# A change to a kernel

A Trainium2 kernel in Tile. Each change is traced through the code before it is run; then its result is given, and at the end why.

## The inputs

From the reference program:

~~~python
D_MODEL = 1024
BATCH = 1
SEQ = 1024
DEPTH = 1
DEC_BATCH = 8
DEC_SEQ = 8
PAST_LEN = 2048
PAGE_SIZE = 128
N_HEADS = 8
Q_LORA = 384
KV_LORA = 256
NOPE_DIM = 128
ROPE_DIM = 64
V_DIM = D_MODEL // N_HEADS
D_CONV = D_MODEL
CONV_W = 3
D_FF = 4 * D_MODEL
Q_BLOCK = 128
ROPE_THETA = 10000.0
EPS = 1e-6
ATTN_SCALE = (NOPE_DIM + ROPE_DIM) ** -0.5
IN_SPLITS = (Q_LORA, Q_LORA + KV_LORA, Q_LORA + KV_LORA + ROPE_DIM,
             Q_LORA + KV_LORA + ROPE_DIM + D_CONV,
             Q_LORA + KV_LORA + ROPE_DIM + 2 * D_CONV,
             Q_LORA + KV_LORA + ROPE_DIM + 3 * D_CONV)
D_IN = Q_LORA + KV_LORA + ROPE_DIM + 3 * D_CONV + 2 * D_MODEL
kernel_name = "hybrid_mla_shortconv_adaln_decoder_step"
_drawn_inputs = setup_inputs
def setup_inputs(seed: int = 0) -> dict:
    key = jax.random.key(seed)
    ks = jax.random.split(key, 24)
    n_pages = PAST_LEN // PAGE_SIZE
    n_used = DEC_BATCH * n_pages
    n_pool = (n_used * 5) // 4
    f32 = jnp.float32
    nrm = lambda k, s, sc: jax.random.normal(k, s, f32) * sc
    page_table = jax.random.permutation(ks[0], n_pool)[:n_used].reshape(DEC_BATCH, n_pages).astype(jnp.int32)
    return {
        "x_prompt": nrm(ks[1], (BATCH, SEQ, D_MODEL), 1.0),
        "x_sample": nrm(ks[2], (DEC_BATCH, DEC_SEQ, D_MODEL), 1.0),
        "cache_ckv": nrm(ks[3], (DEPTH, n_pool, PAGE_SIZE, KV_LORA), 1.0),
        "cache_krope": nrm(ks[4], (DEPTH, n_pool, PAGE_SIZE, ROPE_DIM), 1.0),
        "state_conv": nrm(ks[5], (DEPTH, DEC_BATCH, CONV_W - 1, D_CONV), 0.5),
        "page_table": page_table,
        "c_prompt": nrm(ks[6], (BATCH, D_MODEL), 1.0),
        "c_sample": nrm(ks[7], (DEC_BATCH, D_MODEL), 1.0),
        "w_ada": nrm(ks[8], (DEPTH, D_MODEL, 6 * D_MODEL), 0.5 * D_MODEL ** -0.5),
        "b_ada": nrm(ks[9], (DEPTH, 6 * D_MODEL), 0.02),
        "g_attn": 1.0 + nrm(ks[10], (DEPTH, D_MODEL), 0.02),
        "w_in": nrm(ks[11], (DEPTH, D_MODEL, D_IN), D_MODEL ** -0.5),
        "g_q": 1.0 + nrm(ks[12], (DEPTH, Q_LORA), 0.02),
        "w_q_b": nrm(ks[13], (DEPTH, Q_LORA, N_HEADS * (NOPE_DIM + ROPE_DIM)), Q_LORA ** -0.5),
        "g_kv": 1.0 + nrm(ks[14], (DEPTH, KV_LORA), 0.02),
        "w_kv_b": nrm(ks[15], (DEPTH, KV_LORA, N_HEADS * (NOPE_DIM + V_DIM)), KV_LORA ** -0.5),
        "conv_w": nrm(ks[16], (DEPTH, CONV_W, D_CONV), CONV_W ** -0.5),
        "w_o": nrm(ks[17], (DEPTH, D_MODEL, D_MODEL), D_MODEL ** -0.5),
        "g_mlp": 1.0 + nrm(ks[18], (DEPTH, D_MODEL), 0.02),
        "w_1": nrm(ks[19], (DEPTH, D_MODEL, D_FF), D_MODEL ** -0.5),
        "w_2": nrm(ks[20], (DEPTH, D_FF, D_MODEL), D_FF ** -0.5),
        "g_final": 1.0 + nrm(ks[21], (D_MODEL,), 0.02),
    }
def setup_inputs(seed=0):
    import zlib
    import numpy as np
    out = dict(_drawn_inputs(seed))
    spreads = {}
    factors = {'cache_ckv': 8.0,
     'cache_krope': 8.0,
     'g_q': 8.0,
     'w_q_b': 3.474,
     'g_kv': 2.911,
     'g_mlp': 6.673,
     'g_final': 7.713,
     'state_conv': 2.679}
    for name, (base, spread) in spreads.items():
        noise = np.random.default_rng([zlib.crc32(name.encode()), seed]).standard_normal(out[name].shape)
        drawn = base * np.exp(spread * noise) if base else spread * noise
        out[name] = __import__('jax').numpy.asarray(drawn.astype(out[name].dtype))
    for name, factor in factors.items():
        out[name] = (out[name] * factor).astype(out[name].dtype)
    return out
~~~

## The kernel

This version passes the check below. Parts that the changes do not touch are left out, as marked.

~~~python
from contextlib import ExitStack
import concourse.bass as bass
import concourse.tile as tile
from concourse import mybir
from concourse._compat import with_exitstack
from concourse.masks import make_identity
F32 = mybir.dt.float32
F32R = mybir.dt.float32r
I32 = mybir.dt.int32
AF = mybir.ActivationFunctionType
ALU = mybir.AluOpType
AX = mybir.AxisListType
PSUM = bass.MemoryType.PSUM
DRAM = bass.MemoryType.DRAM
P = 128
D = 1024
KT = D // P
TP = 1024
NSEQ = 8
NTOK = 8
# ... lines 21 to 29 stand in the diff
FF = 4096
NPG = 16
PAST = 2048
NEWK = PAST + NS
EPS = 1e-6
SCALE = (128 + 64) ** -0.5
PG = 2
BK, BV = 3, 3
NB = 13
RQ, RD = 2.5, 3.8
C_GA, C_GM, C_GF, C_GQ, C_GKV, C_CW, C_BADA = 0, 8, 16, 24, 27, 29, 53
NCV = 101
@with_exitstack
def hybrid_step(ctx, tc, xT, cT, wada, cvec, win, wqbs, wqn, wqr, wuk, wuv, wukT, wo, w1, w2,
# ... lines 44 to 46 left out
    def pool(**k):
        if k.get("space") != DRAM:
            k["reuse_waits"] = "tile"
        return tc.tile_pool(**k)
    def scope():
        return ctx.enter_context(ExitStack())
    const = ctx.enter_context(pool(name="const", bufs=1))
    dram = ctx.enter_context(pool(name="dram", bufs=1, space=DRAM))
    def bc(ap, n):
        return ap.unsqueeze(len(ap.shape)).broadcast_to(list(ap.shape) + [n])
    def f(ap):
        return ap.bitcast(F32)
    def split(h, l, src, eng=None):
        nc.scalar.copy(h, src)
        (eng or nc.vector).tensor_tensor(l, src, f(h), ALU.subtract)
    def seqs(ap):
        return ap.rearrange("p (b t) -> p b t", t=NTOK)
    cv = const.tile([P, NCV], F32, name="cv")
    pcc = scope()
# ... lines 66 to 72 left out
    nc.vector.memset(f(ones), 1.0)
    epsq = const.tile([P, 1], F32, name="epsq")
    nc.vector.memset(epsq, EPS)
    mod = const.tile([P, 24, 2, 10], F32, name="mod")
    cl = cc.tile([P, KT, 64], F32R, name="cl")
    A1 = cc.tile([P, KT, 10], F32, name="A1")
    A2 = const.tile([P, KT, 10], F32, name="A2")
    ga_d = dram.tile([NH, P, T], F32, name="ga_d")
    gbc_d = dram.tile([NH, P, T], F32, name="gbc_d")
    qa_d = dram.tile([P, 3, TP], F32, name="qa_d")
# ... lines 83 to 89 stand in the diff
        h = wp.tile([P, 1024], F32R, name="wh", tag="wh")
        l = wp.tile([P, 1024], F32R, name="wl", tag="wl")
        split(h[:, :n], l[:, :n], raw[:, :n], eng)
        return h, l
    def ones_sum(ps, ssum, wk, n):
        sh = wk.tile([P, 364], F32R, name="ssh", tag="ssh")
        sl = wk.tile([P, 364], F32R, name="ssl", tag="ssl")
        split(sh[:, :n], sl[:, :n], ssum)
        nc.tensor.matmul(ps[:, :n], ones, sh[:, :n], start=True, stop=False)
        nc.tensor.matmul(ps[:, :n], ones, sl[:, :n], start=False, stop=True)
    def rsqrt(r, ps, wk, n, C):
        y = wk.tile([P, 364], F32, name="rsy", tag="rsy")
        t = wk.tile([P, 364], F32, name="rst", tag="rst")
        nc.scalar.activation(y[:, :n], ps[:, :n], AF.Ln, bias=epsq, scale=1.0 / C)
        nc.scalar.activation(y[:, :n], y[:, :n], AF.Exp, scale=-0.5)
        nc.scalar.activation(t[:, :n], y[:, :n], AF.Square)
        nc.vector.scalar_tensor_tensor(t[:, :n], ps[:, :n], C * EPS, t[:, :n], ALU.add, ALU.mult)
        nc.vector.tensor_scalar(t[:, :n], t[:, :n], -0.5 / C, 1.5, ALU.mult, ALU.add)
        nc.vector.tensor_tensor(r, y[:, :n], t[:, :n], ALU.mult)
    def ada_load(wp, blk, eng=None):
        hs = []
        for q in range(2):
            h, l = load_w(wp, wada[blk, :, q * 1024:(q + 1) * 1024], 1024, eng if q else None)
            hs.append((h.rearrange("p (k n) -> p k n", k=4), l.rearrange("p (k n) -> p k n", k=4)))
        return hs
    def ada_mm(wk, mm, hs):
        ps = mm()
# ... lines 117 to 123 left out
        lo = wk.tile([10, 256], F32, name="adl", tag="adl", bufs=1)
        md = wk.tile([10, 256], F32, name="adm", tag="adm", bufs=1)
        nc.scalar.copy(lo, ps[32:42, :256])
        nc.vector.tensor_tensor(md, ps[0:10, :256], lo, ALU.add)
        return md
    def ada_fin(mm, blk, md):
# ... lines 130 to 132 left out
        b = cv[:, C_BADA + 2 * blk:C_BADA + 2 * blk + 2]
        nc.vector.tensor_tensor(mod[:, blk], pt[:, :20].rearrange("p (s c) -> p s c", s=2), bc(b, 10), ALU.add)
    def mod_split(uh, ul, x, r, A, B, c0, n, t, wk, pl=False):
        e = min(c0 + n, TP) - c0
        w = t[:, :e]
        nc.vector.scalar_tensor_tensor(w, x[:, :e], A[:, 0:1], r[:, :e], ALU.mult, ALU.mult)
        if pl:
            nc.scalar.activation(w, w, AF.Identity, bias=B[:, 0:1])
            split(uh[:, :e], ul[:, :e], w, nc.gpsimd)
        else:
            nc.scalar.activation(uh[:, :e], w, AF.Identity, bias=B[:, 0:1])
            nc.vector.scalar_tensor_tensor(ul[:, :e], w, B[:, 0:1], f(uh[:, :e]), ALU.add, ALU.subtract)
        if c0 + n > TP:
            s = wk.tile([P, NS], F32, name="mss", tag="mss")
            tt = nc.gpsimd.tensor_tensor
            tt(s, x[:, e:n], r[:, e:n], ALU.mult)
            tt(seqs(s), seqs(s), bc(A[:, 1:9], NTOK), ALU.mult)
            tt(seqs(s), seqs(s), bc(B[:, 1:9], NTOK), ALU.add)
            nc.scalar.copy(uh[:, e:n], s)
            tt(ul[:, e:n], s, f(uh[:, e:n]), ALU.subtract)
    uh, ul = [], []
    def ch_of(t, c0, n):
        return t[c0] if isinstance(t, dict) else t[:, c0:c0 + n]
    def mmk(ps, n, w, c0, k):
        a, b = w[0][:, k * P:(k + 1) * P], w[1][:, k * P:(k + 1) * P]
        h, l = ch_of(uh[k], c0, n), ch_of(ul[k], c0, n)
# ... lines 159 to 161 left out
    def mm24(ps, n, w, c0):
        for k in range(KT):
            mmk(ps, n, w, c0, k)
    pb = scope()
    upool = pb.enter_context(pool(name="upool", bufs=1))
    for k in range(KT):
        uh.append(upool.tile([P, T], F32R, name=f"uh{k}"))
        ul.append(upool.tile([P, T], F32R, name=f"ul{k}"))
    psm = pb.enter_context(pool(name="psm", bufs=4, space=PSUM))
    psx = pb.enter_context(pool(name="psx", bufs=1, space=PSUM, side="right"))
    wp = pb.enter_context(pool(name="wp", bufs=3))
    wk = pb.enter_context(pool(name="wk", bufs=2))
    gw = pb.enter_context(pool(name="gw", bufs=1))
    pdc = scope()
    dc = pdc.enter_context(pool(name="dc", bufs=1, side="right"))
# ... lines 177 to 184 left out
    convs = wk.tile([P, NH, 9, 2], F32, name="convs", bufs=1)
# ... lines 186 to 196 left out
    ssum = gw.tile([P, T], F32, name="ssum", tag="bz")
# ... lines 198 to 208 left out
    def half(i):
        if i < 14:
            hl = hls[i % 3]
        else:
            hl = hls[0] if i == 14 else [gw.tile([P, 1024], F32R, name="w15", tag=t) for t in ("vb", "bz")]
# ... lines 214 to 217 left out
    def rms_cols(dst, pt, wk, parts, n, C):
        st = list(range(0, n - P, P)) + [n - P]
# ... lines 220 to 226 left out
        nc.scalar.activation(r, r, AF.Exp, scale=-0.5)
# ... lines 228 to 237 left out
    nc.scalar.activation(sg, cin, AF.Exp, scale=-1.0)
# ... lines 239 to 246 left out
    sq = gw.tile([P, T], F32, name="sq", tag="vb")
# ... lines 248 to 262 left out
        ps = aux(("S", "tp")[k % 2])
# ... lines 264 to 274 left out
        for w, acc in zip(wq, accs):
# ... lines 276 to 286 left out
        for c0, n in CH:
# ... lines 288 to 294 left out
    def low_tile(kind, j, w, acc=None):
# ... lines 296 to 299 left out
        for ci, (c0, n) in enumerate(CH):
# ... lines 301 to 306 left out
            else:
                sq = wka.tile([P, 364], F32, name="lsq", tag="lsq")
# ... lines 309 to 324 left out
    for c0, n in CH:
        ps = mm()
# ... lines 327 to 354 left out
    st = wk.tile([P, NH, NSEQ, 2], F32, name="st", bufs=1)
# ... lines 356 to 369 left out
    def queries():
# ... lines 371 to 385 left out
        cs = rs[:, 0].unsqueeze(1).broadcast_to([64, NH, 32])
# ... lines 387 to 389 left out
        tt = nc.gpsimd.tensor_tensor
# ... lines 391 to 399 left out
        def put(dst, ps):
            src = ps.rearrange("p (h j s t) -> p s j h t", h=NH, s=2, t=NTOK)
# ... lines 402 to 414 left out
        pl = [aux("o"), aux("o2")]
# ... lines 416 to 440 left out
    def load_k(j, s, g):
        raw = ds.tile([P, PG, 384], F32, name="kraw", tag="kraw", bufs=BK)
# ... lines 443 to 450 left out
    def load_v(j, s, g):
        raw = ds.tile([P, PG, CL], F32, name="nraw", tag="nraw", bufs=BV)
# ... lines 453 to 470 left out
    def decode():
# ... lines 472 to 480 left out
        def p_t(Pp, g):
# ... lines 482 to 485 left out
            PT = ds.tile([P, PG, 4, 64], F32R, name="PT", tag="PT", bufs=2)
            src = pt[:, :PG * P].rearrange("p (g s n) -> p g s n", g=PG, s=2)
# ... lines 488 to 492 left out
        for j in range(4):
# ... lines 494 to 520 left out
            src = pt[:64, :P].rearrange("p (s n) -> p s n", s=2)
# ... lines 522 to 529 left out
            for g in range(NG_):
                PT = PTn
# ... lines 532 to 551 left out
            for c in range(2):
                src = pt[:, c * P:(c + 1) * P].rearrange("p (s h t) -> p h s t", s=2, h=NH)
# ... lines 554 to 573 left out
    NV = TP + 2 + NSEQ * (NTOK + 2)
    NZ = NV - 2
    def tail(c0, n):
        return min(c0 + n, TP) - c0
    def gate_tile(hd, i, w, sh):
        if i == 0:
            sh["vb"] = gw.tile([P, NV], F32, name="vb", tag="vb")
            sh["z"] = gw.tile([P, NV], F32, name="z", tag="z")
            sh["cg"] = gw.tile([P, T], F32, name="cg", tag="cg")
# ... lines 583 to 587 left out
        if i == 2:
            sh["bz"] = gw.tile([P, T], F32, name="bz", tag="bz")
        bz = sh.get("bz")
        for c0, n in CH:
# ... lines 592 to 617 left out
    def dense(first):
# ... lines 619 to 624 left out
        nxt, pend, sh = first, None, {}
        for p, (hd, i) in enumerate(items):
# ... lines 627 to 633 left out
            else:
                if i == 0:
                    sh = {}
# ... lines 637 to 644 left out
        for _ in side:
# ... lines 646 to 661 left out
    def load_s(src, n, tag, bufs):
        raw = wpc.tile([P, 512], F32, name="raw", tag="raw", bufs=2)[:, :n]
# ... lines 664 to 673 left out
    def load_t(pl, src, j):
        h = pl.tile([P, TP], F32R, name=f"lh{j}")
        l = pl.tile([P, TP], F32R, name=f"ll{j}")
        for a in (slice(0, 512), slice(512, 1024)):
            raw = wpc.tile([P, 512], F32, name="raw", tag="raw", bufs=2)
# ... lines 679 to 696 left out
    for _ in dn:
# ... lines 698 to 721 left out
    HB = 512
# ... lines 723 to 730 left out
    def u_rope(hp, c0):
# ... lines 732 to 734 left out
        ps = mmc() if hp else psS.tile([P, 2, 512], F32, name="S", tag="S")[:, 0]
# ... lines 736 to 738 left out
        cs = slice(c0, c0 + HB)
        nc.scalar.copy(stk[0][:64, cs], q[:64])
        nc.vector.tensor_tensor(stk[0][64:, cs], q[:64], f(stk[0][:64, cs]), ALU.subtract)
        nc.scalar.copy(stk[1][64:, cs], q[64:])
        nc.vector.tensor_tensor(stk[1][:64, cs], q[64:], f(stk[1][64:, cs]), ALU.subtract)
    def u_v(hp, kb2):
        vh, vl = vs[hp, kb2] = [wc.tile([P, 2, 256], F32R, name=x_, tag=x_, bufs=6) for x_ in ("vh", "vl")]
        wvh, wvl = w_p[hp][1]
        ps = mmc()
        for u in range(2):
            ks = slice((2 * kb2 + u) * P, (2 * kb2 + u + 1) * P)
            i = 0
            for c in range(2):
                w = slice(c * 256, c * 256 + 256)
# ... lines 753 to 756 left out
        split(vh.rearrange("p a n -> p (a n)"), vl.rearrange("p a n -> p (a n)"), ps)
    def tpc():
        return psm2.tile([P, 4, P], F32, name="tp", tag="tp")
    def u_qk(hd, which, c0):
        if (which, c0) == (0, 0):
            qk[hd] = [wc.tile([P, TP], F32R, name=x_, tag=x_) for x_ in ("qh", "ql", "kh", "kl")]
        h, l = qk[hd][2 * which:2 * which + 2]
        ps = mmc() if hd or which == 0 else tpc().rearrange("p a n -> p (a n)")
        if which == 0:
# ... lines 766 to 768 left out
        cs = slice(c0, c0 + HB)
        split(h[:, cs], l[:, cs], ps)
# ... lines 771 to 774 left out
    def s_tile(hd, i):
# ... lines 776 to 780 left out
        q_ = slice(i * P, (i + 1) * P)
        S = psS.tile([P, 2, 512], F32, name="S", tag="S")
        for e in reversed(range(ne)):
            cs = slice(e * w, (e + 1) * w)
            o = S[:, e, :w]
            nc.tensor.matmul(o, qh[:, q_], kh[:, cs], start=True, stop=False)
            nc.tensor.matmul(o, qh[:, q_], kl[:, cs], start=False, stop=False)
            nc.tensor.matmul(o, ql[:, q_], kh[:, cs], start=False, stop=False)
            nc.tensor.matmul(o, stk[:, q_], khh[:, cs], start=False, stop=False)
            nc.tensor.matmul(o, stk[:, q_], kll[:, cs], start=False, stop=True)
        dg = S[:, ne - 1, w - P:w]
        nc.vector.tensor_tensor(dg, dg, tri, ALU.add)
# ... lines 793 to 796 left out
        Pt = wc.tile([P, TP], F32, name="Pt", tag="Pt", bufs=3)
        sm = wc.tile([P, 1], F32, name="sm", tag="sm", bufs=3)
        nc.scalar.activation(Pt[:, :n].rearrange("p (e w) -> p e w", e=ne), sv, AF.Exp,
                             bias=mx, scale=SCALE, accum_out=sm)
        rc = wc.tile([P, 1], F32, name="rc", tag="rc", bufs=3)
        nc.vector.reciprocal(rc, sm)
        nc.scalar.mul(Pt[:, :n], Pt[:, :n], rc)
        return Pt
    def t_tile(i, Pt, PT):
        u = i % 2
        for b0 in range(0, i + 1, 4):
            nb = min(4, i + 1 - b0)
            if b0 // 4 >= len(PT):
                PT.append([wc.tile([P, 4, 256], F32R, name=x_, tag=x_, bufs=3) for x_ in ("PTh", "PTl")])
# ... lines 811 to 814 left out
            dst = slice(u * P, (u + 1) * P)
            split(h[:, :nb, dst], l[:, :nb, dst], tp[:, :nb])
    def av(hd, m, PT):
        cs = slice(m * 256, (m + 1) * 256)
        ga = wc.tile([P, 256], F32, name="ga", tag="ga")
        gb = wc.tile([P, 256], F32, name="gb", tag="gb", bufs=1)
        nc.sync.dma_start(ga, ga_d[hd, :, cs])
        nc.sync.dma_start(gb, gbc_d[hd, :, cs])
        v_ = slice((hd % 2) * P, (hd % 2) * P + P)
        o = mmc()
        nk = 2 * m + 2
        for b in range(nk):
            c0 = 0 if b < nk - 1 else P
            h, l = (t[:, b % 4, c0:] for t in PT[b // 4])
            vh, vl = (t[:, b % 2, v_] for t in vs[hd // 2, b // 2])
            nc.tensor.matmul(o[:, c0:256], vh, h, start=(b == 0), stop=False)
            nc.tensor.matmul(o[:, c0:256], vl, h, start=False, stop=False)
            nc.tensor.matmul(o[:, c0:256], vh, l, start=False, stop=(b == nk - 1))
# ... lines 833 to 840 stand in the diff
    first = units_pair(0)
# ... lines 842 to 860 stand in the diff
        w_p[hp] = w_pair(hp)
    fill = []
    Ps = {t: s_tile(0, t) for t in range(2)}
    PT, pend = [], None
    NT_ = NH * 8
    for t in range(NT_):
        hd, i = divmod(t, 8)
        if i == 0:
            if hd + 1 < NH:
# ... lines 870 to 874 left out
                if hd % 2 == 0 and hd + 2 < NH:
                    up_ = units_pair(hd // 2 + 1)
                    fill += up_[:2]
                    fill[1] = lambda u=fill[1], p=hd // 2 + 1: w_next(p, u)
                elif hd % 2 == 1:
                    fill += up_[2:4]
            else:
                papc.close()
                pwr.close()
                xlp = ctx.enter_context(pool(name="xlp", bufs=1, side="right"))
                pw = scope()
# ... lines 886 to 896 stand in the diff
                        if k < KT - 1:
# ... lines 898 to 904 stand in the diff
                        mds.append(ada_load(wpd, b + 1))
                    else:
                        wos.extend(load_w(wpd, wo[o]) for o in range(2))
                    md = ada_mm(wkd, mmc, cur)
                    fins.append(lambda: ada_fin(mmc, b, md))
                    if len(fins) > 1:
                        fins.pop(0)()
                def f_wo(o):
                    if fins:
                        fins.pop(0)()
                    wos.append(load_w(wpd, wo[(o + 2) % KT]))
                    ps = mmc()
                    mm24(ps, n0, wos[o], 0)
                    residual(o, ps, 0, 0, n0)
# ... lines 919 to 930 left out
        if i % 2 == 1:
            pend = (hd, i // 2, PT)
            PT = []
    av(*pend)
    for un in fill:
        un()
    pc.close()
    pcc.close()
    psm = ctx.enter_context(pool(name="psm3", bufs=8, space=PSUM))
    pup = scope()
    bfp = pup.enter_context(pool(name="bfp", bufs=1))
    xrp = pup.enter_context(pool(name="xrp", bufs=1))
# ... lines 943 to 982 stand in the diff
        nc.vector.scalar_tensor_tensor(t, ps[:, :n], D * EPS, t, ALU.add, ALU.mult)
        nc.vector.tensor_scalar(t, t, -0.5 / D, 1.5, ALU.mult, ALU.add)
# ... lines 985 to 1034 stand in the diff
        return raw
    def w_form(src):
# ... lines 1037 to 1123 stand in the diff
            tt_v(cols(H12, c), ga[c][:, :NC], cols(U2, c), ALU.add)
            act(H12, c)
        w = w_form(a22)
        for c in C2:
# ... lines 1128 to 1145 stand in the diff
    for p in range(NP_):
        if p >= LEAD:
            up_left(p, sts[p])
        up_rest(p, sts[p], p >= LEAD)
    pup.close()
    pdn = scope()
    hfp = pdn.enter_context(pool(name="hfp", bufs=8))
# ... lines 1153 to 1165 stand in the diff
        ch = chain[kk]
        if which == "a11":
            return w2_half(kk, 0, 0)
        if which == "a12":
            return w2_half(kk, 1, 0)
# ... lines 1171 to 1195 stand in the diff
            for kk in range(g, g + 4):
                pl = wfp if kk % 8 < 3 else wf2
                h, l = (pl.tile([P, 512], F32R, name=x_, tag=x_) for x_ in ("fh", "fl"))
                split(h, l, src_w(which, kk))
                ws.append((h, l))
                hs.append(h_form(name, kk))
            for (m, c), o in ps.items():
                for j in range(4):
                    a, a2 = (t[:, m * P:(m + 1) * P] for t in ws[j])
                    h, l = (cols(t, c) for t in hs[j])
# ... lines 1206 to 1256 stand in the diff
    for m in range(4):
        x_load(m, 1)
        for c in C2:
            residual(m, cols(V[m], c), 1, HT + c * NC, NC)
    down("s4", "b22", d3)
    pch.close()
# ... lines 1263 to 1279 stand in the diff
    nc.vector.tensor_tensor(dst, ps[:, :n], rt[:, 0], ALU.mult)
    for b in range(4):
        o = b ^ 1
        nc.vector.tensor_tensor(sw[o * 32:o * 32 + 32, :n], ps[b * 32:b * 32 + 32, :n],
                                rt[b * 32:b * 32 + 32, 1], ALU.mult)
    nc.gpsimd.tensor_tensor(dst, dst, sw[:, :n], ALU.add)
def _layout(i):
    import numpy as np
    def tiles(w, n):
        K, N = w.shape
        return w.reshape(K // P, P, N // n, n).transpose(2, 1, 0, 3).reshape(N // n, P, -1)
    def vec(v):
        return v.reshape(-1, P).T
    g = {k: np.asarray(v) for k, v in i.items()}
    a = {}
    x = np.concatenate([g["x_prompt"][0], g["x_sample"].reshape(NS, D)], 0)
    a["xT"] = x.T.reshape(KT, P, T).transpose(1, 0, 2)
    c = np.concatenate([g["c_prompt"], g["c_sample"], np.zeros((1, D), np.float32)], 0)
    a["cT"] = c.T.reshape(KT, P, 10).transpose(1, 0, 2)
# ... lines 1299 to 1309 left out
    qa, ckv, kr, bg, cg, xin, gA, gB = np.split(w, s[:-1], 1)
    per = [t[:, h * P:(h + 1) * P] for h in range(KT) for t in (cg, xin, bg, gB, gA)]
    a["win"] = tiles(np.concatenate([qa, ckv, kr, kr] + per, 1), P)
    qb = g["w_q_b"][0].reshape(QL, NH, 192)
# ... lines 1314 to 1317 left out
    kvb = g["w_kv_b"][0].reshape(CL, NH, 256)
# ... lines 1319 to 1321 left out
    a["wukT"] = uk.transpose(2, 1, 0).reshape(P, NH * CL)
    a["wo"] = tiles(g["w_o"][0], P)
    a["w1"] = tiles(g["w_1"][0], P)
# ... lines 1325 to 1334 left out
    pos = np.concatenate([np.arange(TP), np.tile(PAST + np.arange(NTOK), NSEQ)]).astype(f32)
    ang = (inv[:, None] * pos[None]).astype(np.float64)
    cs, sn = np.cos(ang).astype(f32), np.sin(ang).astype(f32)
    a["ropeT"] = np.stack([np.tile(cs, (4, 1)), np.concatenate([sn, -sn, sn, -sn], 0)], 1)
    a["ropeS"] = np.stack([cs[:, TP:].T, sn[:, TP:].T], 1)
# ... lines 1340 to 1342 left out
    k = np.arange(NS)
    dm = np.full((P, 4, NS), neg, f32)
# ... lines 1345 to 1354 left out
_ORDER = ["xT", "cT", "wada", "cvec", "win", "wqbs", "wqn", "wqr", "wuk", "wuv", "wukT", "wo", "w1", "w2",
          "ktab", "ntab", "state", "ptab", "ropeT", "ropeS", "triM", "decM"]
_OUTS = [("yT", (P, KT, T)), ("ckvT", (P, 2, T)), ("krT", (64, T)), ("convT", (P, NH, 9, 2))]
def kernel(**inputs):
# ... lines 1359 to 1364 left out
    for name in _ORDER:
        arr = lay[name]
        arrays[f"in_{name}"] = arr
        args.append(nc.dram_tensor(f"in_{name}", arr.shape, mybir.dt.from_np(arr.dtype), kind="ExternalInput").ap())
    for name, shape in _OUTS:
        args.append(nc.dram_tensor(f"out_{name}", shape, F32, kind="ExternalOutput").ap())
# ... lines 1371 to 1373 left out
    y = np.asarray(r["out_yT"]).transpose(2, 1, 0).reshape(T, D)
# ... lines 1375 to 1382 left out
~~~

## The check

Each version is built for the chip and then run in the instruction-level simulator with its race detector on. The run must end, and the outputs must be finite and agree with the reference within bounds. A version can fail by a data race, a semaphore race, a deadlock, NaN or inf, wrong values, a read of memory that it has not written, or a refusal by the build. The simulator fills memory that was never written with NaN and refuses most reads of bytes that still belong to an earlier tile. Tile gives a tile its slot at its first write; tiles of one tag take their slots in the order in which the code first writes them, while other ready work may be reordered; a deadlock over slots is found when the kernel is built.

## Change 1, to the kernel above

~~~diff
--- before.py
+++ after.py
@@ -21,9 +21,9 @@
 NS = NSEQ * NTOK
 T = TP + NS
 CH = [(0, 364), (364, 362), (726, 362)]
+CW = [(0, 304), (304, 392), (696, 392)]
 HT = T // 2
 NC = HT // 2
-CD = [(0, NC), (NC, NC), (HT, NC), (HT + NC, NC)]
 NH = 8
 QL = 384
 CL = 256
@@ -83,7 +83,7 @@
     ckv_d = dram.tile([P, 2, TP], F32, name="ckv_d")
     kr_d = dram.tile([P, TP], F32, name="kr_d")
     mg_d = dram.tile([NH, P, T], F32, name="mg_d")
-    x1_d = dram.tile([KT, P, T], F32, name="x1_d")
+    x1_d = [[dram.tile([P, HT], F32, name=f"x1_d{k}_{s}") for s in range(2)] for k in range(KT)]
     def load_w(wp, src, n=1024, eng=None):
         raw = wp.tile([P, 1024], F32, name="raw", tag="raw", bufs=2)
         nc.sync.dma_start(raw[:, :n], src)
@@ -833,8 +833,8 @@
         mg = wc.tile([P, 256], F32, name="mg", tag="mg", bufs=1)
         nc.vector.tensor_tensor(mg, o[:, :256], ga, ALU.mult)
         nc.gpsimd.tensor_tensor(mg, mg, gb, ALU.add)
-        if hd == NH - 1 and m * 256 < NC:
-            e = min(256, NC - m * 256)
+        if hd == NH - 1 and m * 256 < CW[1][0]:
+            e = min(256, CW[1][0] - m * 256)
             a = slice(m * 256, m * 256 + e)
             split(uh[hd][0][:, a], ul[hd][0][:, a], mg[:, :e])
         nc.sync.dma_start(mg_d[hd, :, cs], mg)
@@ -842,19 +842,23 @@
     for un in first[:2] + units_head(0) + first[2:]:
         un()
     fins, wos, xh = [], [], []
-    def x_of(k, c0, n):
-        return xh[k][c0 // HT][:, c0 % HT:c0 % HT + n]
+    def pieces(c0, n):
+        for s in range(2):
+            a, b = max(c0, s * HT), min(c0 + n, (s + 1) * HT)
+            if a < b:
+                yield s, a - s * HT, a - c0, b - a
     def u_tiles(k, pl, c0, n):
         return [pl.tile([P, n], F32R, name=f"u{x_}{k}_{c0}", tag=f"u{x_}{k}_{c0}", bufs=1) for x_ in "hl"]
     def residual(k, ps, gsel, c0, n):
         g = mod[:, 16 + k, gsel]
-        e = tail(c0, n)
-        x = x_of(k, c0, n)
-        nc.vector.scalar_tensor_tensor(x[:, :e], ps[:, :e], g[:, 0:1], x[:, :e], ALU.mult, ALU.add)
-        if e < n:
-            t = wk.tile([P, NS], F32, name="rs_", tag="rs_", bufs=2)
-            nc.vector.tensor_tensor(seqs(t), seqs(ps[:, e:n]), bc(g[:, 1:9], NTOK), ALU.mult)
-            nc.gpsimd.tensor_tensor(x[:, e:], x[:, e:], t, ALU.add)
+        for s, a, o, m in pieces(c0, n):
+            x, p_ = xh[s][:, k, a:a + m], ps[:, o:o + m]
+            e = min(s * HT + a + m, TP) - s * HT - a
+            nc.vector.scalar_tensor_tensor(x[:, :e], p_[:, :e], g[:, 0:1], x[:, :e], ALU.mult, ALU.add)
+            if e < m:
+                t = wk.tile([P, NS], F32, name="rs_", tag="rs_", bufs=2)
+                nc.vector.tensor_tensor(seqs(t), seqs(p_[:, e:m]), bc(g[:, 1:9], NTOK), ALU.mult)
+                nc.vector.tensor_tensor(x[:, e:], x[:, e:], t, ALU.add)
     def w_next(hp, un=None):
         if un:
             un()
@@ -886,11 +890,11 @@
                 wpd = pw.enter_context(pool(name="wpd", bufs=4, side="right"))
                 pdd = scope()
                 w0 = pdd.enter_context(pool(name="w0", bufs=1, side="right"))
+                xh.append(xlp.tile([P, KT, HT], F32, name="xl"))
                 wkd = pdd.enter_context(pool(name="wkd", bufs=1, side="right"))
                 mds = [ada_load(wpd, 8 + NB)]
-                n0 = NC
+                n0 = CW[0][1]
                 for k in range(KT):
-                    xh.append([xlp.tile([P, HT], F32, name=f"xl{k}", tag=f"xl{k}")])
                     uh[k], ul[k] = [{0: t} for t in u_tiles(k, w0, 0, n0)]
                 def f_u(q):
                     for k in range(q, KT, 4):
@@ -898,7 +902,7 @@
                             raw = wkd.tile([P, n0], F32, name="mraw", tag="mraw", bufs=2)
                             nc.sync.dma_start(raw, mg_d[k, :, :n0])
                             split(uh[k][0], ul[k][0], raw)
-                        nc.sync.dma_start(xh[k][0], xT[:, k, :HT])
+                        nc.sync.dma_start(xh[0][:, k, :n0], xT[:, k, :n0])
                 def f_ada(b):
                     cur = mds.pop()
                     if b < 23:
@@ -943,40 +947,47 @@
     wk = pup.enter_context(pool(name="wk3", bufs=1))
     pmr = scope()
     upool = pmr.enter_context(pool(name="upool2", bufs=1))
+    wpe = pmr.enter_context(pool(name="wpe", bufs=2))
     mr = pmr.enter_context(pool(name="mr", bufs=2))
     tt_v, tt_g = nc.vector.tensor_tensor, nc.gpsimd.tensor_tensor
+    cr = CW[1][0]
+    C2 = range(2)
     def mm():
         return psm.tile([P, 512], F32, name="mm", tag="mm")
+    def behind(ins):
+        return tc.issue_after(ins.ins if hasattr(ins, "ins") else ins)
     for k in range(KT):
-        raw = mr.tile([P, T - NC], F32, name="mrest", tag="mrest")
-        nc.sync.dma_start(raw, mg_d[k, :, NC:])
-        for c0, n in CD[1:]:
+        raw = mr.tile([P, T - cr], F32, name="mrest", tag="mrest")
+        nc.sync.dma_start(raw, mg_d[k, :, cr:])
+        for c0, n in CW[1:]:
             uh[k][c0], ul[k][c0] = u_tiles(k, upool, c0, n)
-            split(uh[k][c0], ul[k][c0], raw[:, c0 - NC:c0 - NC + n])
+            split(uh[k][c0], ul[k][c0], raw[:, c0 - cr:c0 - cr + n])
+    xh.append(xrp.tile([P, KT, HT], F32, name="xr"))
     for k in range(KT):
-        xh[k].append(xrp.tile([P, HT], F32, name=f"xr{k}", tag=f"xr{k}"))
-        nc.sync.dma_start(xh[k][1], xT[:, k, HT:])
-    ssum = [wk.tile([P, HT], F32, name=f"ssum{i}") for i in range(2)]
+        nc.sync.dma_start(xh[0][:, k, cr:], xT[:, k, cr:HT])
+        nc.sync.dma_start(xh[1][:, k], xT[:, k, HT:])
+    ssum = [wk.tile([P, HT], F32, name=f"ssum{i}") for i in C2]
     def sq_acc(k, c0, n, eng, first):
-        a = ssum[c0 // HT][:, c0 % HT:c0 % HT + n]
-        if first:
-            nc.scalar.activation(a, x_of(k, c0, n), AF.Square)
-        else:
-            sq = wk.tile([P, NC], F32, name="sq2", tag="sq2", bufs=2)
-            nc.scalar.activation(sq, x_of(k, c0, n), AF.Square)
-            eng.tensor_tensor(a, a, sq, ALU.add)
+        for s, a, o, m in pieces(c0, n):
+            x, acc = xh[s][:, k, a:a + m], ssum[s][:, a:a + m]
+            if first:
+                nc.scalar.activation(acc, x, AF.Square)
+            else:
+                sq = wk.tile([P, 392], F32, name="sq2", tag="sq2", bufs=2)
+                nc.scalar.activation(sq[:, :m], x, AF.Square)
+                eng.tensor_tensor(acc, acc, sq[:, :m], ALU.add)
     def rs_of(last, c0, n):
         ps = mm()
         a = ssum[c0 // HT][:, c0 % HT:c0 % HT + n]
-        sh = wk.tile([P, NC], F32R, name="ssh", tag="ssh")
-        sl = wk.tile([P, NC], F32R, name="ssl", tag="ssl")
+        sh = wk.tile([P, NC], F32R, name="ssh", tag="ssh", bufs=2)
+        sl = wk.tile([P, NC], F32R, name="ssl", tag="ssl", bufs=2)
         split(sh, sl, a)
         nc.tensor.matmul(ps[:, :n], ones, sh, start=True, stop=False)
         nc.tensor.matmul(ps[:, :n], ones, sl, start=False, stop=not last)
         for i, s in enumerate(last):
             nc.tensor.matmul(ps[:, :n], f(ones), s, start=False, stop=(i == len(last) - 1))
-        y = wk.tile([P, NC], F32, name="rsy", tag="ssh")
-        t = wk.tile([P, NC], F32, name="rst", tag="ssl")
+        y = wk.tile([P, NC], F32, name="rsy", tag="ssh", bufs=2)
+        t = wk.tile([P, NC], F32, name="rst", tag="ssl", bufs=2)
         nc.scalar.activation(y, ps[:, :n], AF.Ln, bias=epsq, scale=1.0 / D)
         nc.scalar.activation(y, y, AF.Exp, scale=-0.5)
         nc.scalar.activation(t, y, AF.Square)
@@ -985,50 +996,84 @@
         nc.vector.tensor_tensor(a, y, t, ALU.mult)
     tc.keep_in_program_order(nc.scalar.preload_act_table_set("natural_log_exp_and_others"))
     for k in range(KT):
-        sq_acc(k, *CD[0], nc.gpsimd, k == 0)
+        sq_acc(k, *CW[0], nc.gpsimd, k == 0)
+    def wo_load(o, pl=None):
+        if pl is None:
+            return load_w(wpd, wo[o])
+        raw = wpd.tile([P, 1024], F32, name="raw", tag="raw", bufs=2)
+        nc.sync.dma_start(raw, wo[o])
+        h = pl.tile([P, 1024], F32R, name="wh", tag="wh")
+        l = pl.tile([P, 1024], F32R, name="wl", tag="wl")
+        split(h, l, raw)
+        return h, l
+    def mm24_last(ps, n, w, c0):
+        for k in range(KT):
+            a, b = w[0][:, k * P:(k + 1) * P], w[1][:, k * P:(k + 1) * P]
+            h, l = uh[k][c0], ul[k][c0]
+            nc.tensor.matmul(ps[:, :n], a, h, start=(k == 0), stop=False)
+            nc.tensor.matmul(ps[:, :n], a, l, start=False, stop=False)
+            ins = nc.tensor.matmul(ps[:, :n], b, h, start=False, stop=(k == KT - 1))
+        return ins
     def wo_tile(o, w, c0, n):
         ps = mm()
-        mm24(ps, n, w, c0)
+        ins = mm24_last(ps, n, w, c0)
         residual(o, ps, 0, c0, n)
-        sq_acc(o, c0, n, nc.gpsimd if o < KT - 1 else nc.vector, o == 0)
-    def wo_pass(q, chunks):
-        for o in range(KT):
-            if q * KT + o + 2 < 3 * KT:
-                wos.append(load_w(wpd, wo[(o + 2) % KT]))
-            for c0, n in chunks:
-                wo_tile(o, wos[q * KT + o], c0, n)
-    def u_norm(k, half):
-        x, r = xh[k][half], ssum[half]
-        nc.sync.dma_start(x1_d[k, :, half * HT:(half + 1) * HT], x)
-        A, B = A2[:, k], mod[:, 8 + k, 1]
+        sq_acc(o, c0, n, nc.vector, o == 0)
+        for s in C2:
+            if c0 < (s + 1) * HT <= c0 + n:
+                nc.sync.dma_start(x1_d[o][s], xh[s][:, o])
+        return ins
+    forms = {}
+    def form_of(pl, name):
+        forms[name] = [pl.tile([P, 4, HT], F32R, name=name + x_, tag=name + x_) for x_ in "hl"]
+    def form(name, src, q):
+        h, l = (t[:, q:q + 2] for t in forms[name])
+        split(h, l, src[:, q:q + 2])
+    def u_norm(half, q):
+        x, r = xh[half], ssum[half]
+        y = x[:, q:q + 4]
+        tt_v(y, y, r.unsqueeze(1).broadcast_to([P, 4, HT]), ALU.mult)
         e = HT if half == 0 else TP - HT
+        for k in range(q, q + 4):
+            nc.scalar.activation(x[:, k, :e], x[:, k, :e], AF.Identity,
+                                 scale=A2[:, k, 0:1], bias=mod[:, 8 + k, 1, 0:1])
         if e < HT:
-            s, tt = x[:, e:], tt_g
-            tt(s, s, r[:, e:], ALU.mult)
-            tt(seqs(s), seqs(s), bc(A[:, 1:9], NTOK), ALU.mult)
-            tt(seqs(s), seqs(s), bc(B[:, 1:9], NTOK), ALU.add)
-        w = x[:, :e]
-        nc.vector.scalar_tensor_tensor(w, w, A[:, 0:1], r[:, :e], ALU.mult, ALU.mult)
-        nc.scalar.activation(w, w, AF.Identity, bias=B[:, 0:1])
-    forms = {}
-    def form(pl, name, kk, src, eng=None):
-        hl = [pl.tile([P, HT], F32R, name=f"{name}{x_}{kk}", tag=f"{name}{x_}{kk}") for x_ in "hl"]
-        split(*hl, src, eng)
-        forms[name, kk] = hl
-    wo_pass(1, CD[1:2])
-    for c0, n in CD[:2]:
-        rs_of((), c0, n)
-    for k in range(KT):
-        u_norm(k, 0)
-        form(bfp, "b11" if k < 4 else "b21", k % 4, xh[k][0])
-    wo_pass(2, CD[2:])
+            s = y[:, :, e:].rearrange("p k (b t) -> p k b t", t=NTOK)
+            tt_v(s, s, bc(A2[:, q:q + 4, 1:9], NTOK), ALU.mult)
+            tt_v(s, s, bc(mod[:, 8 + q:12 + q, 1, 1:9], NTOK), ALU.add)
+    form_of(bfp, "b11")
+    form_of(bfp, "b21")
+    w8 = {0: wos[KT], 1: wos[KT + 1]}
+    for o in (2, 3):
+        w8[o] = wo_load(o)
+    for o in (4, 5):
+        w8[o] = wo_load(o, wpe)
+    for o in (0, 1):
+        for c0, n in CW[1:]:
+            wo_tile(o, w8[o], c0, n)
+    for o in (6, 7):
+        w8[o] = wo_load(o)
+    for o in range(2, KT):
+        wo_tile(o, w8[o], *CW[1])
+    for o in range(2, KT):
+        ins = wo_tile(o, w8[o], *CW[2])
+        if o == 2:
+            with behind(ins):
+                for c in C2:
+                    rs_of((), c * NC, NC)
+            for q, name in ((0, "b11"), (4, "b21")):
+                u_norm(0, q)
+                for j in (0, 2):
+                    form(name, xh[0][:, q:q + 4], j)
     pdd.close()
     pmr.close()
     pw.close()
     tfp = pup.enter_context(pool(name="tfp", bufs=1))
     pw1 = ctx.enter_context(pool(name="w1p", bufs=6, side="right"))
     wfp = ctx.enter_context(pool(name="wfp", bufs=3, side="right"))
-    p1p = ctx.enter_context(pool(name="p1p", bufs=2, side="right"))
+    LEAD = 3
+    p1p = ctx.enter_context(pool(name="p1p", bufs=LEAD, side="right"))
+    sp = ctx.enter_context(pool(name="sp", bufs=1, side="right"))
     def w_half(src):
         raw = pw1.tile([P, 512], F32, name="raw", tag="raw")
         nc.sync.dma_start(raw, src)
@@ -1037,87 +1082,96 @@
         h, l = (wfp.tile([P, 512], F32R, name=x_, tag=x_) for x_ in ("fh", "fl"))
         split(h, l, src)
         return h, l
+    def cols(t, c):
+        return t[:, c * NC:(c + 1) * NC]
     def product(ps, w, b, c, first, last):
         cs = slice(c * NC, (c + 1) * NC)
         for kk in range(4):
             a, a2 = (t[:, kk * P:(kk + 1) * P] for t in w)
-            h, l = (t[:, cs] for t in forms[b, kk])
+            h, l = (t[:, kk, cs] for t in forms[b])
             nc.tensor.matmul(ps[:, :NC], a, h, start=(first and kk == 0), stop=False, skip_group_check=True)
             nc.tensor.matmul(ps[:, :NC], a, l, start=False, stop=False, skip_group_check=True)
-            nc.tensor.matmul(ps[:, :NC], a2, h, start=False, stop=(last and kk == 3), skip_group_check=True)
+            ins = nc.tensor.matmul(ps[:, :NC], a2, h, start=False, stop=(last and kk == 3), skip_group_check=True)
+        return ins
     def t_forms():
-        b11, b21 = [x[0] for x in xh[:4]], [x[0] for x in xh[4:]]
-        b12, b22 = [x[1] for x in xh[:4]], [x[1] for x in xh[4:]]
-        for c0, n in CD[2:]:
-            rs_of((), c0, n)
-        for kk in range(4):
-            u_norm(kk, 1)
-            u_norm(kk + 4, 1)
-            form(tfp, "b22", kk, b22[kk])
-            tt_v(b11[kk], b12[kk], b11[kk], ALU.subtract)
-            tt_g(b12[kk], b22[kk], b12[kk], ALU.subtract)
-            tt_v(b22[kk], b22[kk], b11[kk], ALU.subtract)
-            form(tfp, "t2", kk, b22[kk])
-        for kk in range(4):
-            form(tfp, "t1", kk, b11[kk])
-        for kk in range(4):
-            form(tfp, "t3", kk, b12[kk])
-        for kk in range(4):
-            tt_g(b21[kk], b21[kk], b22[kk], ALU.subtract)
-            form(tfp, "t4", kk, b21[kk])
+        b11, b21, b12, b22 = xh[0][:, :4], xh[0][:, 4:], xh[1][:, :4], xh[1][:, 4:]
+        for name in ("t2", "t1", "t3", "b22"):
+            form_of(tfp, name)
+        T2 = tfp.tile([P, 4, HT], F32, name="t2f", tag="t4h")
+        u_norm(1, 0)
+        u_norm(1, 4)
+        h_ = [slice(q, q + 2) for q in (0, 2)]
+        for s in h_:
+            tt_v(b12[:, s], b12[:, s], b11[:, s], ALU.subtract)
+            tt_v(T2[:, s], b22[:, s], b12[:, s], ALU.subtract)
+            form("t2", T2, s.start)
+        for s in h_:
+            form("t1", b12, s.start)
+        for s in h_:
+            tt_v(b11[:, s], T2[:, s], b11[:, s], ALU.subtract)
+            form("t3", b11, s.start)
+        for s in h_:
+            form("b22", b22, s.start)
+        for s in h_:
+            tt_v(b21[:, s], b21[:, s], T2[:, s], ALU.subtract)
+        form_of(tfp, "t4")
+        for s in h_:
+            form("t4", b21, s.start)
     NP_ = FF // P // 2
     h_d = {}
     def slot(q):
-        return (xlp if q < 8 else xrp).tile([P, HT], F32, name="slot", tag=f"xl{q}" if q < 8 else f"xr{q - 8}")
-    C2 = range(2)
-    def cols(t, c):
-        return t[:, c * NC:(c + 1) * NC]
+        return xh_up[q // 8][:, q % 8]
+    xh_up = list(xh)
     def up_left(p, st):
-        a11, a12 = st["u"] = [w_half(w1[2 * p, :, q * 512:q * 512 + 512]) for q in range(2)]
+        st["u"] = [w_half(w1[2 * p, :, q * 512:q * 512 + 512]) for q in range(2)]
         st["al"] = [mm() for _ in C2]
         st["p1"] = p1p.tile([P, HT], F32, name="p1", tag="p1")
-        w = w_form(a11)
+        w = w_form(st["u"][0])
         for c in C2:
-            product(st["al"][c], w, "b11", c, True, False)
+            ins = product(st["al"][c], w, "b11", c, True, False)
             nc.scalar.copy(cols(st["p1"], c), st["al"][c][:, :NC])
+        return ins
     def up_left2(p, st):
         w = w_form(st["u"][1])
         for c in C2:
             product(st["al"][c], w, "b21", c, False, True)
+    def act(H, c, src=None):
+        h = cols(H, c)
+        nc.scalar.activation(h, h if src is None else src, AF.Relu)
+        nc.scalar.activation(h, h, AF.Square)
     def up_rest(p, st, whole):
         a11, a12 = st["u"]
         a21, a22 = [w_half(w1[2 * p + 1, :, q * 512:q * 512 + 512]) for q in range(2)]
-        s1, s2, s3 = (slot(q + 8 * (p % 2))[:, :512] for q in range(3))
-        tt_g(s1, a21, a22, ALU.add)
-        tt_g(s2, s1, a11, ALU.subtract)
+        tt_s = tt_g if whole else tt_v
+        s1, s2, s3 = (sp.tile([P, 512], F32, name=x_, tag=x_) for x_ in ("s1", "s2", "s3"))
+        U2, U3, H11 = (slot(q) for q in ((8, 9, 10), (2, 3, 4))[p % 2])
+        H22, H12, H21, T1, T2, T3, T4 = (slot(q) for q in (11, 12, 13, 14, 15, 0, 1))
+        p1 = st["p1"]
+        tt_s(s1, a21, a22, ALU.add)
+        tt_s(s2, s1, a11, ALU.subtract)
+        if not whole:
+            for c in C2:
+                act(H11, c, st["al"][c][:, :NC])
         be, ga = [mm() for _ in C2], [mm() for _ in C2]
-        U2, U3 = slot(5), slot(6)
-        p1 = st["p1"]
-        H11, H21, H22, T1, T2, T3, T4, H12 = (slot(q) for q in (12, 13, 14, 3, 11, 15, 4, 7))
         w = w_form(s2)
         for c in C2:
             product(be[c], w, "t2", c, True, False)
             tt_v(cols(U2, c), be[c][:, :NC], cols(p1, c), ALU.add)
-        tt_g(s2, a12, s2, ALU.subtract)
+        tt_s(s2, a12, s2, ALU.subtract)
         w = w_form(s1)
         for c in C2:
             product(ga[c], w, "t1", c, True, False)
-        tt_g(s3, a11, a21, ALU.subtract)
+        tt_s(s3, a11, a21, ALU.subtract)
         w = w_form(s3)
         for c in C2:
             product(be[c], w, "t3", c, False, False)
             tt_v(cols(U3, c), be[c][:, :NC], cols(p1, c), ALU.add)
             tt_v(cols(H22, c), ga[c][:, :NC], cols(U3, c), ALU.add)
+            act(H22, c)
         if whole:
             up_left2(p, st)
-        def act(H, c, src=None):
-            h = cols(H, c)
-            nc.scalar.activation(h, h if src is None else src, AF.Relu)
-            tt_g(h, h, h, ALU.mult)
-        for c in C2:
-            act(H22, c)
-        for c in C2:
-            act(H11, c, st["al"][c][:, :NC])
+            for c in C2:
+                act(H11, c, st["al"][c][:, :NC])
         w = w_form(s2)
         for c in C2:
             product(ga[c], w, "b22", c, False, True)
@@ -1128,18 +1182,18 @@
             product(be[c], w, "t4", c, False, True)
             tt_v(cols(H21, c), be[c][:, :NC], cols(p1, c), ALU.add)
             act(H21, c)
-        for c in C2:
-            tt_v(cols(T1, c), cols(H12, c), cols(H11, c), ALU.subtract)
-            tt_g(cols(T3, c), cols(H22, c), cols(H12, c), ALU.subtract)
-            tt_v(cols(T2, c), cols(H22, c), cols(T1, c), ALU.subtract)
-            tt_v(cols(T4, c), cols(H21, c), cols(T2, c), ALU.subtract)
+        tt_v(T1, H12, H11, ALU.subtract)
+        tt_v(T3, H22, H12, ALU.subtract)
+        tt_v(T2, H22, T1, ALU.subtract)
+        tt_v(T4, H21, T2, ALU.subtract)
         for n_, t in (("b11", H11), ("b21", H21), ("b22", H22), ("t1", T1), ("t2", T2), ("t3", T3), ("t4", T4)):
             d = h_d[n_, p] = dram.tile([P, HT], F32, name=f"h_{n_}_{p}")
             nc.sync.dma_start(d, t)
-    LEAD = 2
     sts = [{} for _ in range(NP_)]
-    for p in range(LEAD):
-        up_left(p, sts[p])
+    ins = [up_left(p, sts[p]) for p in range(LEAD)][1]
+    with behind(ins):
+        for c in C2:
+            rs_of((), HT + c * NC, NC)
     for p in range(LEAD):
         up_left2(p, sts[p])
     t_forms()
@@ -1153,13 +1207,13 @@
     acp = pdn.enter_context(pool(name="acp", bufs=1))
     wk = pdn.enter_context(pool(name="wk4", bufs=1))
     wf2 = pdn.enter_context(pool(name="wf2", bufs=5))
-    xrp = pdn.enter_context(pool(name="xrq", bufs=1))
+    xop = pdn.enter_context(pool(name="xop", bufs=1))
     pch = scope()
     chp = pch.enter_context(pool(name="chp", bufs=1))
-    ssum = [wk.tile([P, HT], F32, name=f"ssum{i}") for i in C2]
+    ssum = [wk.tile([P, HT], F32, name=f"ssd{i}") for i in C2]
     p1, p5, U, V = ([acp.tile([P, HT], F32, name=f"{n_}_{m}") for m in range(4)] for n_ in ("p1", "p5", "uu", "vv"))
     chain = [chp.tile([P, 512], F32, name=f"ch{kk}") for kk in range(NP_)]
-    xh = [[None, None] for _ in range(KT)]
+    xh = [None, xop.tile([P, KT, HT], F32, name="xo")]
     def w2_half(kk, row, half):
         return w_half(w2[2 * kk + row, :, half * 512:half * 512 + 512])
     def src_w(which, kk):
@@ -1171,25 +1225,25 @@
         if which == "a22":
             return w2_half(kk, 1, 1)
         if which == "s1":
-            tt_g(ch, w2_half(kk, 0, 1), w2_half(kk, 1, 1), ALU.add)
+            tt_v(ch, w2_half(kk, 0, 1), w2_half(kk, 1, 1), ALU.add)
         elif which == "s2":
-            tt_g(ch, ch, w2_half(kk, 0, 0), ALU.subtract)
+            tt_v(ch, ch, w2_half(kk, 0, 0), ALU.subtract)
         elif which == "s4":
-            tt_g(ch, w2_half(kk, 1, 0), ch, ALU.subtract)
+            tt_v(ch, w2_half(kk, 1, 0), ch, ALU.subtract)
         else:
             t = w2_half(kk, 0, 0)
-            tt_g(t, t, w2_half(kk, 0, 1), ALU.subtract)
+            tt_v(t, t, w2_half(kk, 0, 1), ALU.subtract)
             return t
         return ch
     turn = [0]
     def h_form(name, kk):
         turn[0] += 1
-        raw = slot(turn[0] % 4)
+        raw = xh_up[0][:, turn[0] % 8]
         nc.sync.dma_start(raw, h_d[name, kk])
         hl = [hfp.tile([P, HT], F32R, name=f"g{x_}", tag=f"g{x_}") for x_ in "hl"]
         split(*hl, raw)
         return hl
-    def down(which, name, done):
+    def down(which, name, done, after=None):
         ps = {(m, c): mm() for c in C2 for m in range(4)}
         for g in range(0, NP_, 4):
             ws, hs = [], []
@@ -1206,51 +1260,53 @@
                     z, e = g == 0 and j == 0, g == NP_ - 4 and j == 3
                     nc.tensor.matmul(o[:, :NC], a, h, start=z, stop=False)
                     nc.tensor.matmul(o[:, :NC], a, l, start=False, stop=False)
-                    nc.tensor.matmul(o[:, :NC], a2, h, start=False, stop=e)
+                    ins = nc.tensor.matmul(o[:, :NC], a2, h, start=False, stop=e)
                 if g == NP_ - 4:
-                    done(m, c, o[:, :NC])
+                    done(m, c, o[:, :NC], ins)
+            if after and g == 0:
+                after(ins)
     def x_load(k, half):
-        t = xh[k][half] = xrp.tile([P, HT], F32, name=f"xo{k}", tag=f"xo{k}")
-        nc.sync.dma_start(t, x1_d[k, :, half * HT:(half + 1) * HT])
+        nc.sync.dma_start(xh[half][:, k], x1_d[k][half])
     def keep(ts):
-        return lambda m, c, ps: nc.scalar.copy(cols(ts[m], c), ps)
-    def d6(m, c, ps):
+        return lambda m, c, ps, ins: nc.scalar.copy(cols(ts[m], c), ps)
+    def d6(m, c, ps, ins):
         tt_v(cols(U[m], c), ps, cols(p1[m], c), ALU.add)
-        tt_g(cols(V[m], c), cols(U[m], c), cols(p5[m], c), ALU.add)
-    def late_sq(k, c0, first=False):
-        sq_acc(k, c0, NC, nc.gpsimd if k % 2 else nc.vector, first)
-        if k % 3 == 1:
-            x = x_of(k, c0, NC)
-            nc.scalar.mul(x, x, cv[:, C_GF + k:C_GF + k + 1])
+        tt_v(cols(V[m], c), cols(U[m], c), cols(p5[m], c), ALU.add)
     def f_out(c0, n):
-        r = ssum[c0 // HT][:, c0 % HT:c0 % HT + n]
+        s, a = c0 // HT, c0 % HT
         for k in range(KT):
-            o = x_of(k, c0, n)
-            if k % 3 == 1:
-                tt_g(o, o, r, ALU.mult)
-            else:
-                nc.vector.scalar_tensor_tensor(o, o, cv[:, C_GF + k:C_GF + k + 1], r, ALU.mult, ALU.mult)
+            o = xh[s][:, k, a:a + n]
+            nc.vector.scalar_tensor_tensor(o, o, cv[:, C_GF + k:C_GF + k + 1], ssum[s][:, a:a + n], ALU.mult, ALU.mult)
             nc.sync.dma_start(yT[:, k, c0:c0 + n], o)
-    def d3(m, c, ps):
+    def d3(m, c, ps, ins):
         c0 = HT + c * NC
         residual(m, ps, 1, c0, NC)
-        late_sq(m, c0, m == 0)
-    def d7(m, c, ps):
+        sq_acc(m, c0, NC, nc.vector, m == 0)
+    def d7(m, c, ps, ins):
         c0, u = HT + c * NC, cols(U[m], c)
         tt_v(u, ps, u, ALU.add)
         v = cols(p5[m], c)
-        tt_g(v, v, u, ALU.add)
+        tt_v(v, v, u, ALU.add)
         residual(4 + m, v, 1, c0, NC)
-        late_sq(4 + m, c0)
-    def d4(m, c, ps):
+        sq_acc(4 + m, c0, NC, nc.vector, False)
+    def d4(m, c, ps, ins):
         residual(4 + m, ps, 1, c * NC, NC)
-        late_sq(4 + m, c * NC, m == 0)
-    def d2(m, c, ps):
+        sq_acc(4 + m, c * NC, NC, nc.vector, m == 0)
+    sqs = {}
+    def d2(m, c, ps, ins):
         residual(m, ps, 1, c * NC, NC)
-        late_sq(m, c * NC)
-        if m == 3:
-            rs_of((), c * NC, NC)
-            f_out(c * NC, NC)
+        if m < 2:
+            sq_acc(m, c * NC, NC, nc.vector, False)
+        else:
+            sqs[m, c] = wk.tile([P, NC], F32, name="sql", tag="sql", bufs=4)
+            nc.scalar.activation(sqs[m, c], cols(xh[0][:, m], c), AF.Square)
+        if (m, c) == (2, 1):
+            with behind(ins):
+                rs_of((sqs[2, 0], sqs[3, 0]), 0, NC)
+            f_out(0, NC)
+        if (m, c) == (3, 1):
+            rs_of((sqs[2, 1], sqs[3, 1]), NC, NC)
+            f_out(NC, NC)
     down("a11", "b11", keep(p1))
     down("s1", "t1", keep(p5))
     down("s2", "t2", d6)
@@ -1263,17 +1319,20 @@
     for m in range(4):
         x_load(4 + m, 1)
     down("s3", "t3", d7)
-    xrp = pdn.enter_context(pool(name="xlq", bufs=1))
+    xlq = pdn.enter_context(pool(name="xlq", bufs=1))
+    xh[0] = xlq.tile([P, KT, HT], F32, name="xlo")
     for m in range(4):
         x_load(4 + m, 0)
         x_load(m, 0)
         for c in C2:
             residual(4 + m, cols(U[m], c), 1, c * NC, NC)
             residual(m, cols(p1[m], c), 1, c * NC, NC)
-    for c0, n in CD[2:]:
-        rs_of((), c0, n)
-        f_out(c0, n)
-    down("a22", "t4", d4)
+    def right_out(ins):
+        for c in C2:
+            with behind(ins):
+                rs_of((), HT + c * NC, NC)
+            f_out(HT + c * NC, NC)
+    down("a22", "t4", d4, right_out)
     down("a12", "b21", d2)
 def rope(nc, wk, dst, ps, rt, n):
     sw = wk.tile([P, 512], F32, name="rsw", tag="rsw", bufs=1)
~~~

### Trace

1. Hunks in order.
- `CD` is replaced by `CW`, with widths 304/392/392.
- `x1_d` becomes 16 DRAM tiles.
- `av` pre-splits head 7 up to column 304.
- `pieces` and `residual` index whole-half tiles `xh[s]`.
- `xl` becomes one tile, and f_u loads only columns :304.
- The rest of mg and x load from 304.
- Pool `wpe` is new. The ssh and ssl tags get bufs=2, and sq2 is 392 wide.
- wo is loaded once more instead of twice, with `w8` and `mm24_last`.
- `u_norm` and the forms are batched into `[P,4,HT]` tiles.
- LEAD becomes 3, pool `sp` is added, and the slots are renumbered.
- In the down phase, `rs_of` moves inside `down` through `after`, and `sqs` is new. Gpsimd work moves to vector.

2. Chunks. HT=544, NC=272, T=1088. `pieces(304,392)` gives (s0, a304, o0, 240) and (s1, a0, o240, 152). `pieces(696,392)` gives (s1, a152, o0, 392). In `residual`, the last chunk has e = 1024-544-152 = 328, leaving 64 sample columns, which matches NS. At c0=816, e = 208 and 64 remain. The chunks sum to 1088.

3. Head 7. For m=0, e=256. For m=1, e=48 and the slice is 256:304. The tile from `u_tiles(k, w0, 0, n0)` is 304 wide, so it is filled exactly. Heads 0 to 6 come from `mg_d[k, :, :n0]`.

4. Is every byte of x written before it is read? `xh[0][:, k, :n0]` comes from f_u. `xh[0][:, k, cr:]` and `xh[1][:, k]` are loaded before the CW[1:] tiles. The x1 store tests `c0 < (s+1)*HT <= c0+n`: chunk 304..696 stores half 0, and chunk 696..1088 stores half 1. Each store is traced after its residual and before `u_norm` overwrites x. Tile orders both accesses.

5. wo weights. f_ada appends two entries and f_wo eight, so wos[8] is wo[0] and wos[9] is wo[1]. wpd has four slots: 8, 9, then o=2 and 3 in the slots of wos[6] and wos[7], which f_wo has finished with. o=4 and 5 sit in wpe. o=6 and 7 take the slots of wos[8] and wos[9], whose readers (o=0,1 on both chunks) are traced first. No slot cycle arises.

6. ssum. CW[0] with k==0 and CW[1:] with o==0 initialise 0..304, 304..696 and 696..1088. Every column starts with a Square into the accumulator. sq2 is 392 wide and the largest m is 392.

7. `u_norm`. x·r is formed, then Identity with scale A and bias B on :e. The tail does s·A+B on `[P,4,8,8]` views. This equals the old x·A·r+B. For half 1, e=480.

8. `t_forms`. b12 becomes b12-b11 = T1. T2 = b22-T1. b11 becomes T2-b11 = b22-b12, which is T3. b21-T2 is T4. The scratch `t2f` shares tag t4h with bufs=1; its last reader is the b21 subtraction, traced before the t4 form is written. Values and slot both close.

9. PSUM in the up phase, eight banks. Three `al` pairs take six and two `rs_of` tiles take two. For p=0, act(H11) reads al[0] before be and ga are written: al1 and al2 hold four, be and ga four, total eight. For p≥3, al, be and ga hold six.

10. Slots. Even p uses U2/U3/H11 = 8/9/10 and odd p uses 2/3/4. The others are 11..15, 0 and 1. All are distinct within one p, and p1 has its own pool. Between iterations, Tile orders the stores to `h_d` before the rewrites.

11. Down phase: can `right_out` deadlock? `down` holds eight mm tiles, all first written at g=0, and `rs_of` asks for a ninth. That ninth waits for (0,0), which d4 reads at g=12. Matmuls for g=4..12 need only the fh, fl, gh and gl tiles, half 0 of x, and ssum[0]. None of them needs the output of `rs_of`, and they create no new mm tile. They are ready work and may pass the waiting matmul. `issue_after` only puts `rs_of` behind the g=0 matmul, never the later ones behind `rs_of`. The mm tiles of the final `down` come after in tag order. No cycle closes; the statistic is merely late.

12. `d2`. Order is c outer, m inner. At (2,1), sqs[2,0] and sqs[3,0] exist and the six earlier banks have already had their last reads. At (3,1), sqs[2,1] and sqs[3,1] exist. Tag sql has four buffers for four tiles. ssum[0] holds rows 4..7 and 0..1, and `last` adds rows 2 and 3. Those matmuls pair `f(ones)` with an F32 operand, `start=False`, and stop on the last one. Eight squares in all.

13. x tiles in the down phase. `xh[1]` is `xo`, loaded by x_load before use. `xh[0]` is `xlo`, assigned before the half-0 loads. `h_form` cycles through `xh_up[0]`, whose pool `xlp` stays open.

14. Space in the wo phase, in bytes.
- Left: bfp 34816, xrp 17408, wk3 12352, upool2 50176, wpe 16384, mr 6272, sum 137408.
- Right: xlp 17408, wpd 40960, w0 19456, wkd at least 4480, sum 82304.
- With the const pool, the total is roughly 222900.

15. Down phase. hfp 34816, acp 34816, wk4 16704, wf2 20480, xop 17408, chp 32768, right side 54656, and const, so about 214850. The up phase is about 209500.

16. The Trainium skill's SBUF page gives 224 KiB active (229376) and about 208 KiB (212992) once the scratch for software-generated descriptors is set aside. Both totals lie under the first figure, and both exceed the second, one by about 9.9 KB. Every printed DMA is issued from `nc.sync`, which needs no such ring. The lines that create `nc`, where the reserve would be set, are left out. The printed lines do not settle this question.

17. Weighing. Indices, algebra, bank counts and slot order all close. The riskiest new access is the ninth mm tile in `right_out`; it is closed because the later g matmuls do not depend on it. The remaining real exposure is a refusal for SBUF space if the full 16 KiB reserve applies. A cycle over the banks is a lesser exposure. The expectation is a pass, held with moderate confidence.

Verdict before the run: it passes the check (chance of passing: 62 in 100).

### Result

The version was refused by the build.

~~~text
ValueError: Not enough space for pool "wpe" with 16 kb per partition, max_allocated=0 in MemoryType.SB. There was 11.78125 kb per partition left
  Pool allocated at kernel.py:950
  line 1431, in kernel: hybrid_step(tc, *args)
~~~

## Why change 1 failed

Another version passed the same check. Against the failing version:

~~~diff
--- before.py
+++ after.py
@@ -1042,7 +1042,6 @@
             tt_v(s, s, bc(A2[:, q:q + 4, 1:9], NTOK), ALU.mult)
             tt_v(s, s, bc(mod[:, 8 + q:12 + q, 1, 1:9], NTOK), ALU.add)
     form_of(bfp, "b11")
-    form_of(bfp, "b21")
     w8 = {0: wos[KT], 1: wos[KT + 1]}
     for o in (2, 3):
         w8[o] = wo_load(o)
@@ -1061,19 +1060,23 @@
             with behind(ins):
                 for c in C2:
                     rs_of((), c * NC, NC)
-            for q, name in ((0, "b11"), (4, "b21")):
-                u_norm(0, q)
-                for j in (0, 2):
-                    form(name, xh[0][:, q:q + 4], j)
+            u_norm(0, 0)
+            for j in (0, 2):
+                form("b11", xh[0][:, :4], j)
+            u_norm(0, 4)
     pdd.close()
     pmr.close()
     pw.close()
     tfp = pup.enter_context(pool(name="tfp", bufs=1))
+    form_of(tfp, "b21")
+    for j in (0, 2):
+        form("b21", xh[0][:, 4:], j)
     pw1 = ctx.enter_context(pool(name="w1p", bufs=6, side="right"))
     wfp = ctx.enter_context(pool(name="wfp", bufs=3, side="right"))
     LEAD = 3
-    p1p = ctx.enter_context(pool(name="p1p", bufs=LEAD, side="right"))
-    sp = ctx.enter_context(pool(name="sp", bufs=1, side="right"))
+    psu = scope()
+    p1p = psu.enter_context(pool(name="p1p", bufs=LEAD, side="right"))
+    sp = psu.enter_context(pool(name="sp", bufs=1, side="right"))
     def w_half(src):
         raw = pw1.tile([P, 512], F32, name="raw", tag="raw")
         nc.sync.dma_start(raw, src)
@@ -1122,8 +1125,10 @@
     def slot(q):
         return xh_up[q // 8][:, q % 8]
     xh_up = list(xh)
+    def w_halves(t):
+        return [w_half(w1[t, :, q * 512:q * 512 + 512]) for q in range(2)]
     def up_left(p, st):
-        st["u"] = [w_half(w1[2 * p, :, q * 512:q * 512 + 512]) for q in range(2)]
+        st["u"] = w_halves(2 * p)
         st["al"] = [mm() for _ in C2]
         st["p1"] = p1p.tile([P, HT], F32, name="p1", tag="p1")
         w = w_form(st["u"][0])
@@ -1140,8 +1145,8 @@
         nc.scalar.activation(h, h if src is None else src, AF.Relu)
         nc.scalar.activation(h, h, AF.Square)
     def up_rest(p, st, whole):
-        a11, a12 = st["u"]
-        a21, a22 = [w_half(w1[2 * p + 1, :, q * 512:q * 512 + 512]) for q in range(2)]
+        a11, a12 = st["u"] if whole else w_halves(2 * p)
+        a21, a22 = w_halves(2 * p + 1)
         tt_s = tt_g if whole else tt_v
         s1, s2, s3 = (sp.tile([P, 512], F32, name=x_, tag=x_) for x_ in ("s1", "s2", "s3"))
         U2, U3, H11 = (slot(q) for q in ((8, 9, 10), (2, 3, 4))[p % 2])
@@ -1201,6 +1206,7 @@
         if p >= LEAD:
             up_left(p, sts[p])
         up_rest(p, sts[p], p >= LEAD)
+    psu.close()
     pup.close()
     pdn = scope()
     hfp = pdn.enter_context(pool(name="hfp", bufs=8))
~~~

The pool allocator runs out of SBUF. `wpe` has `bufs=2` and two tags, `wh` and `wl`, of 4096 bytes each. That makes 16384 bytes, the 16 kb of the message.

Already open on the left are bfp 34816, xrp 17408, wk3 12352 and upool2 50176, together 114752. On the right are xlp 17408, wpd 40960, w0 19456 and at least 4480 for wkd, together 82304. With about 3700 for const, close to 200800 bytes are in use. The message leaves 12064 bytes. Against the skill's roughly 208 KiB usable that implies about 200,800 in use, which agrees. `wpe` is 4320 bytes short, and `mr` would need 6272 more, so the phase exceeds the limit by 10592.

The change adds `wpe` while bfp already holds both `form_of(bfp, "b11")` and `form_of(bfp, "b21")`. The repair drops the second and writes `form_of(tfp, "b21")` after `pmr.close()`. That frees 17408 bytes in this phase and leaves about 6816. This is a cure: b21 is split from the normalised x once upool2, wpe and mr are gone. The deciding rule is the usable size, from the skill and confirmed by the message.

On a chip. The build refuses this version, so no program exists and nothing reaches a chip.

The trace in hindsight. Step 14 nearly reached the fault with about 222900; the message implies about 223,400. Step 16 then left 212992 against 229376 open, and step 17 forecast a pass. That only `nc.sync` DMAs were visible was taken as a possible release from the reserve, although the skill deducts it without such a condition.

Step 15's 214850 also exceeds the about 208 KiB usable, a second refusal (not run). The passing version closes `p1p` and `sp` with `psu.close()`, freeing 12672 bytes.

Steps 9 and 10 never counted the `raw` slots of `w1p`, `bufs=6`. With `LEAD = 3`, three `up_left` calls fill all six. `up_rest(0)` then loads a21, which needs one of these six slots. But a11 is still to be read by `tt_s(s2, s1, a11, ALU.subtract)`, where s1 needs a21, and last by `tt_s(s3, a11, a21, ALU.subtract)`. The other five slots are also held for reads in `up_rest`. That is a slot cycle (not run), so step 17's statement that slot order closes was false. The passing version reloads through `w_halves(2 * p)`, so the six tiles of the lead calls are no longer held for `up_rest`.

To carry over. When a change adds a pool or raises a lead count, add up every pool open at that line, and at each later line until the pool it adds or enlarges closes, against the about 208 KiB usable on trn2, and treat an excess as a refusal. Then count the tiles of each tag held across the loads that their last reader needs.
